# A change to a kernel

A Trainium2 kernel in raw Bass. Each change is traced through the code before it is run; then its result is given, and at the end why.

## The inputs

From the reference program:

~~~python
D_MODEL = 1024
BATCH = 1
SEQ = 1024
DEPTH = 1
DEC_BATCH = 8
DEC_SEQ = 1
PAST_LEN = 8192
PAGE_SIZE = 128
N_META = 16
MIX_WIDTH = D_MODEL
CONV_CH = MIX_WIDTH // 2
CONV_WIDTH = 3
RET_HEADS = 4
QK_DIM = (MIX_WIDTH // 2) // RET_HEADS
V_DIM = (MIX_WIDTH // 2) // RET_HEADS
RET_WIDTH = RET_HEADS * V_DIM
CHUNK = 128
D_FF = 4 * D_MODEL
ROPE_BASE = 10000.0
EPS = 1e-6
IN_WIDTHS = (CONV_CH, CONV_CH, CONV_CH, RET_HEADS * QK_DIM, RET_HEADS * QK_DIM, RET_WIDTH, RET_WIDTH)
IN_TOTAL = sum(IN_WIDTHS)
SPLITS = tuple(int(s) for s in np.cumsum(IN_WIDTHS)[:-1])
kernel_name = "hymba_conv_retention_decode_step"
_drawn_inputs = setup_inputs
def setup_inputs(seed: int = 0) -> dict:
    key = jax.random.key(seed)
    ks = jax.random.split(key, 16)
    f32 = jnp.float32
    return {
        "x_prompt": jax.random.normal(ks[0], (BATCH, SEQ, D_MODEL), f32),
        "x_sample": jax.random.normal(ks[1], (DEC_BATCH, DEC_SEQ, D_MODEL), f32),
        "cache_conv": jax.random.normal(ks[2], (DEPTH, DEC_BATCH, CONV_WIDTH - 1, CONV_CH), f32),
        "state_ret": 0.5 * jax.random.normal(ks[3], (DEPTH, DEC_BATCH, RET_HEADS, QK_DIM, V_DIM), f32),
        "meta_tokens": jax.random.normal(ks[4], (N_META, D_MODEL), f32),
        "norm_mix": 1.0 + 0.02 * jax.random.normal(ks[5], (DEPTH, D_MODEL), f32),
        "w_in": jax.random.normal(ks[6], (DEPTH, D_MODEL, IN_TOTAL), f32) * D_MODEL ** -0.5,
        "conv_w": jax.random.normal(ks[7], (DEPTH, CONV_WIDTH, CONV_CH), f32) * CONV_WIDTH ** -0.5,
        "w_out": jax.random.normal(ks[8], (DEPTH, MIX_WIDTH, D_MODEL), f32) * MIX_WIDTH ** -0.5,
        "norm_mlp": 1.0 + 0.02 * jax.random.normal(ks[9], (DEPTH, D_MODEL), f32),
        "w_up": jax.random.normal(ks[10], (DEPTH, D_MODEL, D_FF), f32) * D_MODEL ** -0.5,
        "w_down": jax.random.normal(ks[11], (DEPTH, D_FF, D_MODEL), f32) * D_FF ** -0.5,
        "norm_final": 1.0 + 0.02 * jax.random.normal(ks[12], (D_MODEL,), f32),
    }
def setup_inputs(seed=0):
    import zlib
    import numpy as np
    out = dict(_drawn_inputs(seed))
    spreads = {}
    factors = {'norm_mlp': 3.573, 'norm_final': 2.859}
    for name, (base, spread) in spreads.items():
        noise = np.random.default_rng([zlib.crc32(name.encode()), seed]).standard_normal(out[name].shape)
        drawn = base * np.exp(spread * noise) if base else spread * noise
        out[name] = __import__('jax').numpy.asarray(drawn.astype(out[name].dtype))
    for name, factor in factors.items():
        out[name] = (out[name] * factor).astype(out[name].dtype)
    return out
~~~

## The kernel

This version passes the check below. Parts that the changes do not touch are left out, as marked.

~~~python
from contextlib import ExitStack
import concourse.bass as bass
import numpy as np
from concourse import mybir
from concourse.alu_op_type import AluOpType as ALU
F32 = mybir.dt.float32
F32R = mybir.dt.float32r
ACT = mybir.ActivationFunctionType
P = 128
D = 1024
META = 16
SEQ = 1024
SAMPLES = 8
PAST = 8192
HEADS = 4
DFF = 4 * D
EPS = 1e-6
DK = 128
KT = D // P
PROMPT = META + SEQ
COLS = PROMPT + SAMPLES
XT = -(-COLS // P)
LAST = COLS - (XT - 1) * P
TAIL = PROMPT - (XT - 1) * P
NT = 3
TW = (COLS - META) // NT
START = [META + TW * t for t in range(NT)]
INUNITS = 6
CH = D // 2
SCALE = float(DK) ** -0.5
U0, C0, B0, Q0, K0, V0, G0 = (4 * i for i in range(7))
GMIX, GMLP, CW, CACHE = 0, KT, 2 * KT, 2 * KT + 12
PROWS = CACHE + SAMPLES * 2 * 4
GAM, GAMP, GAMT, KDEC, KDECT = range(5)
G_IN = 2 * XT
G_HEAD = INUNITS * NT
G_OUT = G_IN + HEADS * G_HEAD
U_IN = 4
U_OUT = U_IN + HEADS * INUNITS
LOADS_OUT = [1 + 2 * HEADS] * 3 + [1]
HALF = (COLS - META) // 2
TQ = HALF // 2
SEQ_OUT = [(n, l) for n in range(KT) for l in ((0, 1) if n < 4 else (1, 0))]
GROUPS = len(SEQ_OUT)
A_OP = ((0, 0), 1, (0, 1), 2, 0, (1, 1), 3)
BANK = (0, 1, 0, 1, 2, 1, 2)
STARTS = (True, True, False, False, True, False, False)
UNITS = DFF // P // 2
LASTU = UNITS - 1
BLOCKS = 8
DN = [(b, n, (0, 1)) for b in range(BLOCKS) for n in range(4 if b < BLOCKS - 1 else 1)] + [(BLOCKS - 1, n, (t,)) for t in range(2) for n in range(1, 4)]
ND = len(DN)
NW = 4 * BLOCKS
FINAL_AT = {(NW, 3): 0, (NW + 1, 0): 1, (NW + 1, 5): 2, (NW + 2, 3): 3}
NORM_AT = {(NW + 1, 1): 0, (NW + 1, 3): 1, (NW + 2, 1): 2, (NW + 2, 6): 3}
def dn_slot(wi):
    return wi - NW + 4 if wi >= NW - 2 else 1 if wi > 4 and wi % 2 else 0
ACC = [[(4, 1), (5, 1), (6, 1), (7, 1)], [(0, 1), (7, 0), (1, 1), (2, 1)], [(0, 0), (3, 1), (1, 0), (2, 0)], [(3, 0), (4, 0), (5, 0), (6, 0)]]
OF_STEP = (None, 1, 0, 3, 3, 2, 1)
FIRST_AT = (2, 3, 4, 6)
def cols(half):
    c0 = META + HALF * half
    return c0, c0 + HALF
def mid_step(n):
    return {0: {4: 0}, 1: {1: 1, 4: 2}, 2: {1: 3, 4: 4}, 3: {1: 5, 4: 6}}[n]
def wide(t, first=0):
    return (first, START[0] + TW) if t == 0 else (START[t], START[t] + TW)
CONV0 = META - 2
def unit_cols(n, t):
    return wide(t) if n < 2 else wide(t, CONV0) if n < 4 else narrow(t)
def narrow(t):
    return START[t], START[t] + TW
WARM = (7, 12)
AHEAD = {}
for _wi in range(5, 10):
    for _i in range(7):
        AHEAD.setdefault(min(28 + (28 * (_wi - 5) + 4 * _i) // 5 + 1, 55), []).append((_wi, _i))
FINAL = [(l, c, c + P) for l in range(2) for c in (0, P)] + [(0, 256, 384), (None, 496, HALF), (0, 384, 496), (1, 256, 384), (1, 384, 496)]
REST = 5
def chunk_step(half):
    return half - 15 if 15 <= half <= 15 + XT else None
def tok(i):
    return P * i, min(P * i + P, COLS)
def program(nc, io):
    ctx = ExitStack()
    with ctx:
        place = [16512]
        def at(name, shape, dt, offset):
            return nc.alloc_sbuf_tensor_at(name, [P, *shape], dt, offset=offset)
        def region(size):
            here = place[0]
            place[0] = here + -(-size // 32) * 32
            assert place[0] <= 229344, place[0]
            return here
        def sem(name):
            return ctx.enter_context(nc.semaphore(name))
# ... lines 97 to 112 left out
        OP = 4 * 4 * HALF
# ... lines 114 to 140 left out
        S = at("S", [P], F32, region(512))
# ... lines 142 to 156 left out
        O_END = o + 4 * OP
        S_LAST = z0 + 4 * OP
        S_NEXT = S_LAST + 4 * 2 * HALF
        assert S_NEXT + 4 * HALF <= ident_at
        OP_HI = (z0, a + 2 * OP, a, y, z0 + 2 * OP, y + 2 * OP, o)
        OP_LO = (z0 + OP, a + 3 * OP, a + OP, y + OP, z0 + 3 * OP, y + 3 * OP, o + OP)
# ... lines 163 to 168 left out
        up_raw = [at(f"up_raw{s}", [2, KT, P], F32, w + 8192 * (1 - s)) for s in range(2)]
        o2 = o + 2 * OP
        SLOT = [w2 + 4096 * i for i in range(4)] + [o2 + 4096 * i for i in range(3)]
        up_hi = [at(f"up_hi{i}", [4, P], F32R, SLOT[i]) for i in range(7)]
        up_lo = [at(f"up_lo{i}", [4, P], F32R, SLOT[i] + 2048) for i in range(7)]
        up_s = [at(f"up_s{i}", [512], F32, p) for i, p in enumerate((S_NEXT, o2 + 12288, O_END, o2 + 12288 + 2176))]
        up_s0 = [up_s[0], at("up_f1", [512], F32, w), at("up_f2", [512], F32, w + 2048), up_s[3]]
        std_row = [at("std_row0", [2, TQ], F32, o2 + 12288), at("std_row1", [2, TQ], F32, O_END)]
        std_col = at("std_col", [12], F32, S_NEXT + 2080)
        h_in = at("h_in", [4, HALF], F32, w)
        dn_raw = [at("dn_raw0", [4, 2, P], F32, w + OP), at("dn_raw1", [4, 2, P], F32, o2 + 12288)]
        dn_s = [at(f"dn_s{i}", [2, P], F32, w + OP + 4096 + 1024 * i if i < 3 else S_NEXT) for i in range(4)]
        assert OP + 4096 + 3072 <= 16384
        a1 = at("a1", [4, HALF], F32, o2)
        def mid_place(par, j, lo):
            at_q = 7 * par + j
            return (OP_LO if lo else OP_HI)[at_q // 2] + OP // 2 * (at_q % 2)
        m_hi = [[at(f"m_hi{p}_{j}", [2, HALF], F32R, mid_place(p, j, 0)) for j in range(7)] for p in range(2)]
        m_lo = [[at(f"m_lo{p}_{j}", [2, HALF], F32R, mid_place(p, j, 1)) for j in range(7)] for p in range(2)]
        m_raw = [[at(f"m_raw{p}_{j}", [2, HALF], F32, mid_place(p, j, 1)) for j in range(7)] for p in range(2)]
        SECOND = [w, w + 2048, w + 4096, w + 6144, w2 + 14336, o2 + OP, region(2048)]
        FREE = [mid_place(0, j, lo) for j in range(7) for lo in range(2)]
        def dn_place(n, i):
            if n == 0:
                return SLOT[i // 2] + 2048 * (i % 2)
            if n == 1:
                return SECOND[i]
            return FREE[(7 * (n - 2) + i) // 2] + 2048 * ((7 * (n - 2) + i) % 2)
# ... lines 197 to 202 left out
        def hid_half(n, l):
            return hid[:, n, META + HALF * l:META + HALF * l + HALF]
        def gain_at(n):
            return prm[:, GMLP + n:GMLP + n + 1]
        def acc(n, which):
            row, half = ACC[n][which]
            return hid[:, row, META + HALF * half:META + HALF * half + HALF]
        h_dram = nc.dram_tensor("h_dram", (P, KT, COLS - META), F32, kind="Internal").ap()
        s_dram = nc.dram_tensor("s_dram", (COLS - META,), F32, kind="Internal").ap()
        r_dram = nc.dram_tensor("r_dram", (COLS - META,), F32, kind="Internal").ap()
        m_dram = nc.dram_tensor("m_dram", (UNITS, P, 7, HALF), F32, kind="Internal").ap()
        pair = [ctx.enter_context(nc.psum_tensor(f"pair{i}", [P, 2, 512], F32)) for i in range(4)]
        bank = [pair[i // 2][:, i % 2, :] for i in range(8)]
        MAIN = bank[0:3]
        O_B, SC_B, KT_B, S_B, SMP_B = bank[3:8]
        XT_B = [(bank[3], bank[4]), (bank[5], bank[6])]
# ... lines 219 to 244 left out
        h_saved = [sem(f"h_saved{n}") for n in range(KT)]
        up_in, up_sums, up_high, up_ready = [sem("up_in0"), sem("up_in1")], sem("up_sums"), sem("up_high"), sem("up_ready")
        up_done, s1_done, x_copied, up_read = sem("up_done"), sem("s1_done"), sem("x_copied"), sem("up_read")
        up_scaled, mid_set, mid_sums = sem("up_scaled"), sem("mid_set"), sem("mid_sums")
        first_saved, rest_saved = [sem(f"first_saved{i}") for i in range(2)], [sem(f"rest_saved{i}") for i in range(2)]
        c22_saved, c21_saved = [sem(f"c22_saved{i}") for i in range(2)], [sem(f"c21_saved{i}") for i in range(2)]
        dn_in, dn_sums, dn_high, dn_ready = [sem("dn_in0"), sem("dn_in1")], sem("dn_sums"), sem("dn_high"), sem("dn_ready")
        dn_done, dn_read = sem("dn_done"), sem("dn_read")
        mid_in, mid_high, mid_ready = [sem(f"mid_in{j}") for j in range(7)], sem("mid_high"), sem("mid_ready")
        h_back, closed, gathered = [sem(f"h_back{i}") for i in range(4)], sem("closed"), sem("gathered")
        fT_done, fsq_done, fstd_done, frstd_done, f_ready = (sem(n) for n in (
            "fT_done", "fsq_done", "fstd_done", "frstd_done", "f_ready"))
        dve_own, passed = sem("dve_own"), sem("passed")
        def stores(passes, parity):
            return 16 * ((passes + 1 - parity) // 2)
        def wait_alone(engine, semaphore, value):
            engine.wait_ge(semaphore, value)
            engine.sem_inc(passed, 1)
        w_in_t = io["w_in"][0].rearrange("(k p) n -> p k n", p=P)
# ... lines 264 to 267 left out
        IN_TILES = [K0, Q0, U0, C0, G0, B0]
        K_ORDER = [k for k in range(KT) if k != HEADS - 1] + [HEADS - 1]
        def raw_loaded_in(h, n):
            return 16 * (2 + n // 3) + 32 * h
        def half_bank(i):
            return bank[BANK[i]]
        def out_pair(gi):
            return pair[gi % 3 if gi < 12 else 3 if gi == 12 else (gi - 1) % 3]
        def final_bank(i):
            return pair[(3, 2, 3, 2, 3, 2, 1, 0, 3)[i]]
        def final_rows(i):
            l, c0, c1 = FINAL[i]
            return (c1 - c0) * (2 if l is None else 1)
        def unit(slot, ktiles):
            return w_raw[:, slot, :].rearrange("p (k n) -> p k n", k=ktiles)
        block = ctx.enter_context(nc.Block())
        @block.sync
        def _(sp):
# ... lines 286 to 300 left out
            def load_v(u):
                sp.dma_start(unit(u, 2), w_in_t[:, 2 * u:2 * u + 2, V0 * P:(V0 + 4) * P]).then_inc(raw_in[u], 16)
# ... lines 303 to 330 left out
            def load_out(n):
                sp.wait_ge(w_ready, U_OUT + n - 1)
                sp.dma_start(unit(n % 2, KT), w_out_t[:, :, P * n:P * n + P]).then_inc(raw_in[n % 2], 16)
            def load_up(u):
                for i in range(2):
                    c0 = P * (u + UNITS * i)
                    sp.dma_start(up_raw[u % 2][:, i, :, :], w_up_t[:, :, c0:c0 + P]).then_inc(up_in[u % 2], 16)
            def save_h(n):
                sp.wait_ge(h_done, 2 * n + 2)
                sp.dma_start(h_dram[:, n, :], hid[:, n, META:COLS]).then_inc(h_saved[n], 16)
            for n in range(KT):
                load_out(n)
# ... lines 343 to 361 left out
            def store_row(q, j):
                which = (0, 6, 2).index(j)
                sp.wait_ge(mid_set, 4 * q + which + 1)
                sp.dma_start(m_dram[q, :, j, :], hid_half(j, 0)).then_inc((first_saved, c22_saved, c21_saved)[which][q % 2], 16)
            def store_sums(q):
                sp.wait_ge(mid_sums, 4 * q + 4)
                sp.dma_start(m_dram[q, :, 3:6, :], hid[:, 3:6, META:META + HALF]).then_inc(rest_saved[q % 2], 16)
                sp.dma_start(m_dram[q, :, 1, :], hid_half(1, 0)).then_inc(rest_saved[q % 2], 16)
            def load_down(wi):
                b, n = wi // 4, wi % 4
                for i in range(2):
                    for j in range(2):
                        c0 = P * (n + 4 * i)
                        sp.dma_start(dn_raw[wi % 2][:, 2 * i + j, :, :], w_down_t[:, 16 * j + 2 * b:16 * j + 2 * b + 2, c0:c0 + P]).then_inc(dn_in[wi % 2], 16)
            def load_mid(m):
                b, j = m // 7, m % 7
                for i in range(2):
                    sp.wait_ge(first_saved[i], stores(2 * b + 2, i))
                    sp.wait_ge(c22_saved[i], stores(2 * b + 2, i))
                    sp.wait_ge(c21_saved[i], stores(2 * b + 2, i))
                    sp.wait_ge(rest_saved[i], 2 * stores(2 * b + 2, i))
                if b:
                    sp.wait_ge(mid_high, m - 6)
                if b == 0:
                    sp.wait_ge(up_done, 7 * LASTU + j // 2 + 1)
                elif b == 1:
                    sp.wait_ge(up_done, 7 * UNITS)
                else:
                    sp.wait_ge(dn_done, 28 * (b - 1))
                sp.dma_start(m_raw[b % 2][j][:, :, :], m_dram[2 * b:2 * b + 2, :, j, :].rearrange("u p c -> p u c")).then_inc(mid_in[j], 16)
            def load_h(n, i):
                which = (1, 0, 3, 2)[i]
                f, l = n + 4 * (which // 2), which % 2
                if n:
                    sp.wait_ge(dn_read, 7 * (n - 1) + FIRST_AT[i])
                sp.dma_start(h_in[:, i, :], h_dram[:, f, HALF * l:HALF * l + HALF]).then_inc(h_back[i], 16)
            sp.wait_ge(up_ready, 7)
            load_up(2)
            for q in range(LASTU):
                store_row(q, 0)
                store_row(q, 6)
                store_row(q, 2)
                if q + 3 < UNITS:
                    sp.wait_ge(up_ready, 7 * q + 14)
                    load_up(q + 3)
# ... lines 407 to 411 left out
            for m in range(1, 5):
                load_mid(m)
            store_row(LASTU, 0)
            load_mid(5)
            load_mid(6)
            sp.wait_ge(up_ready, 7 * UNITS)
            load_down(1)
            store_row(LASTU, 6)
            store_row(LASTU, 2)
            for n in range(KT):
                sp.wait_ge(h_saved[n], 16)
            for i in range(4):
                load_h(0, i)
            load_mid(7)
            load_mid(8)
            for wi in range(NW):
                b, n = wi // 4, wi % 4
                if wi + 2 < NW:
                    sp.wait_ge(dn_ready, 7 * wi + 7)
                    load_down(wi + 2)
                if b == 0 and n < 3:
                    for i in range(4):
                        load_h(n + 1, i)
                if b < BLOCKS - 1:
                    for j in ((2,), (3, 4), (5, 6), ())[n] if b == 0 else ((0, 1, 2), (3, 4), (5, 6), ())[n]:
                        load_mid(7 * (b + 1) + j)
                if wi == 1:
                    store_sums(LASTU)
            sp.wait_ge(dn_done, 7 * (NW - 4))
            sp.dma_start(gain_f[:, :], io["norm_final"].unsqueeze(0).to_broadcast([P, D])).then_inc(gain_in, 16)
            for i, (l, c0, c1) in enumerate(FINAL):
                sp.wait_ge(f_ready, i + 1)
# ... lines 444 to 458 left out
        def _(pool):
            g = nc.gpsimd
            def gain(slot, loaded, gtile, ktiles=KT, k0=0):
                pool.wait_ge(raw_in[slot], loaded)
                wt = unit(slot, ktiles)
                gb = prm[:, gtile + k0:gtile + k0 + ktiles].unsqueeze(2).to_broadcast([P, ktiles, 1024 // ktiles])
                g.tensor_tensor(wt, wt, gb, ALU.mult).then_inc(w_gained, 1)
# ... lines 466 to 474 left out
            def head(h, last):
                for n in range(INUNITS):
# ... lines 477 to 480 left out
                    if n < 2:
                        for t in range(NT):
# ... lines 483 to 485 left out
                            dst = (k_rot, q_rot)[n]
                            g.tensor_tensor(dst[:, a0:a1], rot1[:, s, 0:a1 - a0], rot2[:, s, 0:a1 - a0], ALU.add).then_inc(rot_added, 1)
                    if n == 1:
                        pool.wait_ge(rot_added, 6 * h + 6)
# ... lines 490 to 508 left out
            def residual(n):
                g.tensor_tensor(hid[:, n, META:COLS], x_hi[:, n, META:COLS], x_lo[:, n, META:COLS], ALU.add).then_inc(xs_done, 1)
            def up_sum(u, i):
                raw = up_raw[u % 2]
# ... lines 513 to 524 left out
                if i == 0:
                    g.tensor_tensor(sums[0][:, :], a21, a22, ALU.add).then_inc(up_sums, 1)
                elif i == 1:
                    pool.wait_ge(up_sums, 4 * u + 1)
# ... lines 529 to 547 left out
            def down_sum(wi):
# ... lines 549 to 552 left out
                else:
                    pool.wait_ge(up_ready, 7 * UNITS)
                if wi == 1:
                    pool.wait_ge(mid_ready, 10)
                g.tensor_tensor(dn_s[0][:, :, :], a21, a22, ALU.add).then_inc(dn_sums, 1)
                pool.wait_ge(dn_sums, 4 * wi + 1)
                g.tensor_tensor(dn_s[1][:, :, :], dn_s[0][:, :, :], a11, ALU.subtract).then_inc(dn_sums, 1)
# ... lines 560 to 562 left out
            def down_low(wi, i):
                n = dn_slot(wi)
                src = dn_raw[wi % 2][:, 2 * A_OP[i][0] + A_OP[i][1], :, :] if i in (0, 2, 5) else dn_s[A_OP[i]][:, :, :]
                pool.wait_ge(dn_high, 7 * wi + i + 1)
                g.tensor_tensor(dn_lo[n][i][:, :, :], src, dn_hi[n][i][:, :, :], ALU.subtract).then_inc(dn_ready, 1)
            for wi in range(NW):
                down_sum(wi)
                for i in range(7):
                    down_low(wi, i)
            def close(q):
                b, n, ts = DN[q]
                c0, c1 = TQ * ts[0], TQ * (ts[-1] + 1)
                for which, seen in ((2, 1), (1, 2), (3, 5)):
                    pool.wait_ge(dn_read, 7 * q + (seen if q >= NW else 7))
                    c = acc(n, which)[:, c0:c1]
                    g.tensor_tensor(c, c, a1[:, n, c0:c1], ALU.add).then_inc(closed, 1)
            def gather(n):
                for which in range(4):
                    l = which % 2
                    g.tensor_copy(rest_f[:, n + 4 * (which // 2), 20 * l:20 * l + 20], acc(n, which)[:, 496:HALF]).then_inc(gathered, 1)
            for q in range(NW - 4, ND):
                close(q)
# ... lines 585 to 592 left out
        def _(act):
            s = nc.scalar
            def high(slot, dst_slot, used, dst=w_hi):
                if used is not None:
                    act.wait_ge(main_done, used)
                s.activation(dst[:, dst_slot, :], w_raw[:, slot, :], ACT.Copy).then_inc(w_high, 1)
            act.sem_inc(state_out, 16)
            act.sem_inc(S_out, 16)
            def x_high(i):
                c0, c1 = tok(i)
                for hf in range(2):
                    act.wait_ge(xT_done, 2 * i + hf + 1)
                    src = XT_B[i % 2][hf][:, :].rearrange("p (k c) -> p k c", c=P)[:, :, 0:c1 - c0]
                    s.activation(x_hi[:, 4 * hf:4 * hf + 4, c0:c1], src, ACT.Copy).then_inc(xhi_done, 1)
# ... lines 607 to 645 left out
            def y_high(parts, l):
                c0, c1 = cols(l)
                for k0, k1 in parts:
                    ins = s.activation(y_hi[:, k0:k1, l, :], y_raw[:, k0:k1, c0:c1], ACT.Copy)
                ins.then_inc(yhi_done, 1)
# ... lines 651 to 711 left out
            def square(gi):
                n, l = SEQ_OUT[gi]
                act.wait_ge(h_done, gi + 1)
                if gi == 0:
                    act.wait_ge(S_out, 16 * HEADS + 16)
                if gi > 2:
                    act.wait_ge(ssq_done, gi - 2)
                s.activation(ssq_h[:, l, :] if n == 0 else h_sq[:, :], hid_half(n, l), ACT.Square).then_inc(hsq_done, 1)
            def first_block(k):
                if k:
                    act.wait_ge(t1_done, k)
                s.activation(b_one[:, :], hid_half(k, 0), ACT.Copy, scale=gain_at(k)).then_inc(one_done, 1)
            def op_split(i, k):
# ... lines 725 to 732 left out
                if i in (1, 4):
                    s.activation(b_hi[i][:, k, :], src, ACT.Copy).then_inc(op_high[i], 1)
                else:
                    s.activation(b_hi[i][:, k, :], src, ACT.Copy, scale=gain_at(n)).then_inc(op_high[i], 1)
            def block_split(i):
                act.wait_ge(t3_done if i == 3 else t4_done, 4)
                act.wait_ge(main_done, G_OUT + GROUPS)
                n0 = 0 if i == 3 else 4
                s.activation(b_hi[i][:, :, :], hid[:, n0:n0 + 4, META:META + HALF], ACT.Copy).then_inc(op_high[i], 1)
            def std_rows(t):
                act.wait_ge(sum_done, t + 1)
                if t == 1:
                    act.wait_ge(ssq_done, GROUPS - 2)
                s.activation(std_row[t][0:1, :, :], pair[3][0:1, :, 0:TQ], ACT.Sqrt, scale=1.0 / D, bias=eps[0:1, :]).then_inc(std2_done, 1)
            def up_source(u, i):
                if i in (0, 2, 5):
                    r, c = A_OP[i]
                    return up_raw[u % 2][:, r, 4 * c:4 * c + 4, :]
                return (up_s if u else up_s0)[A_OP[i]][:, :].rearrange("p (k n) -> p k n", n=P)
            def up_split(u, i):
                if u:
                    act.wait_ge(up_done, 7 * (u - 1) + i + 1)
                else:
                    act.wait_ge(main_done, G_OUT + GROUPS - (2 if i < 2 else 0))
                if i in (0, 2, 5):
                    act.wait_ge(up_in[u % 2], 32 * (u // 2 + 1))
                else:
                    act.wait_ge(up_sums, 4 * u + A_OP[i] + 1)
                s.activation(up_hi[i][:, :, :], up_source(u, i), ACT.Copy).then_inc(up_high, 1)
# ... lines 762 to 773 left out
                    op_split(0, n)
                if gi in (2, 4, 6, 8):
                    op_split(4, gi // 2 - 1)
                if n >= 4:
                    op_split(1 if l == 1 else 2, n - 4)
            def down_split(wi, i):
                n = dn_slot(wi)
                if wi == 0:
                    act.wait_ge(up_done, 7 * LASTU + i // 2 + 1)
                elif wi < 5:
                    act.wait_ge(dn_done, 7 * (wi - 1) + i + 1)
                elif wi == 5:
                    act.wait_ge(dn_read, 7 * 4)
                elif n < 2:
                    act.wait_ge(dn_done, 7 * (wi - 2) + i + 1)
                else:
                    act.wait_ge(dn_done, 7 * (NW - 4))
                if i in (0, 2, 5):
                    act.wait_ge(dn_in[wi % 2], 64 * (wi // 2 + 1))
                    src = dn_raw[wi % 2][:, 2 * A_OP[i][0] + A_OP[i][1], :, :]
                else:
                    act.wait_ge(dn_sums, 4 * wi + A_OP[i] + 1)
                    src = dn_s[A_OP[i]][:, :, :]
                s.activation(dn_hi[n][i][:, :, :], src, ACT.Copy).then_inc(dn_high, 1)
            def mid_split(m):
                b, j = m // 7, m % 7
                act.wait_ge(mid_in[j], 16 * (b + 1))
                s.activation(m_hi[b % 2][j][:, :, :], m_raw[b % 2][j][:, :, :], ACT.Copy).then_inc(mid_high, 1)
            def squared(q, which):
                act.wait_ge(up_scaled, 4 * q + which + 1)
                x = (hid_half(0, 0), hid_half(6, 0), hid_half(2, 0), hid_half(3, 1))[which]
                s.activation(x, x, ACT.Square).then_inc(mid_set, 1)
            up_split(0, 2)
            SPLITS = {(0, 0): ((0, 3),), (0, 1): ((0, 4),), (0, 2): ((0, 5),), (0, 3): ((0, 6),), (0, 4): ((1, 0),), (0, 5): ((1, 1), (1, 2), (1, 3)),
                      (0, 6): (), (1, 0): ((1, 4), (1, 5)), (1, 1): ((1, 6), (2, 0)), (1, 2): ((2, 1),), (1, 3): ((2, 2),), (1, 4): ((2, 3), (2, 4))}
            for q in range(UNITS):
                for i in range(7):
                    if i == 0:
# ... lines 812 to 815 left out
                        else:
                            act.wait_ge(t4_done, 1)
                        act.wait_ge(up_done, 7 * q + 1)
                        s.activation(hid_half(0, 1).rearrange("p (t c) -> p t c", c=TQ), pair[0][:, :, 0:TQ], ACT.Copy).then_inc(s1_done, 1)
                        if q == 1:
# ... lines 821 to 824 left out
                    if q == 0 and i == 2:
                        act.wait_ge(up_done, 3)
                        act.wait_ge(op_low[3], 1)
                        s.activation(hid_half(0, 0).rearrange("p (t c) -> p t c", c=TQ), pair[0][:, :, 0:TQ], ACT.Copy).then_inc(x_copied, 1)
# ... lines 829 to 843 left out
                        block_split(3 + 2 * i)
                    if q == 0 and i == 2:
                        for k in range(4):
                            op_split(6, k)
            for q, (b, n, ts) in enumerate(DN):
                for i in range(7):
                    if b < BLOCKS - 1 and i in mid_step(n):
                        mid_split(7 * (b + 1) + mid_step(n)[i])
                    if q < 4:
                        down_split(q + 1, i)
                    elif q < 8:
                        for wi, j in AHEAD.get(7 * q + i, ()):
                            down_split(wi, j)
                    elif q + 2 < NW:
                        down_split(q + 2, i)
                    if q == 0 and i == 3:
                        squared(LASTU, 3)
                    if q == 0 and i == 0:
                        mid_split(6)
            for i in range(len(FINAL)):
# ... lines 864 to 871 left out
        def _(dve):
            d = nc.vector
            def low(slot, dst_slot, high_count, lo=w_lo, hi=w_hi):
                dve.wait_ge(w_high, high_count)
                d.tensor_tensor(lo[:, dst_slot, :], w_raw[:, slot, :], hi[:, dst_slot, :], ALU.subtract).then_inc(w_ready, 1)
# ... lines 877 to 879 left out
            def read_v(i):
                rows = tok(i)[1] - tok(i)[0]
                gi = max(2 * i - 1, 0)
                dve.wait_ge(main_done, gi + 1)
                d.tensor_scalar(v[0:rows, i, :], MAIN[gi % 3][0:rows, :], rstd_x[0:rows, i:i + 1], None, ALU.mult).then_inc(main_read, 1)
            def read_r(i):
                c0, c1 = tok(i)
                gi = 2 * i + 2 if i < XT - 1 else 2 * i + 1
                dve.wait_ge(main_done, gi + 1)
                d.tensor_copy(rstd_b[:, c0:c1], MAIN[gi % 3][:, 0:c1 - c0]).then_inc(main_read, 1)
            def row_rms(i):
                rows = tok(i)[1] - tok(i)[0]
                dve.wait_ge(stdx_done, i + 1)
                d.reciprocal(rstd_x[0:rows, i:i + 1], std_x[0:rows, i:i + 1]).then_inc(rstdx_done, 1)
                dve.wait_ge(rstdx_done, i + 1)
                d.tensor_scalar(diag[0:rows, i % 2, 0:rows], ident[0:rows, 0:rows], rstd_x[0:rows, i:i + 1], None, ALU.mult).then_inc(diag_done, 1)
            dve.wait_ge(ident_in, 16)
            def x_low(i):
                c0, c1 = tok(i)
                for hf in range(2):
                    dve.wait_ge(xhi_done, 2 * i + hf + 1)
                    src = XT_B[i % 2][hf][:, :].rearrange("p (k c) -> p k c", c=P)[:, :, 0:c1 - c0]
                    d.tensor_tensor(x_lo[:, 4 * hf:4 * hf + 4, c0:c1], src, x_hi[:, 4 * hf:4 * hf + 4, c0:c1], ALU.subtract).then_inc(xlo_done, 1)
            for i in range(XT):
                if i != 1:
# ... lines 905 to 927 left out
            OWN = 3
            def retention(h, step):
                if step:
# ... lines 931 to 936 left out
                    else:
                        dve.wait_ge(S_ready, 9 * h + c)
                        d.scalar_tensor_tensor(out=S[:, :], in0=S[:, :], scalar=hsc[:, bass.ds(h, 1), gp:gp + 1].rearrange("p a b -> p (a b)"),
                                               in1=S_B[:, 0:P], op0=ALU.mult, op1=ALU.add).then_inc(S_ready, 1)
                if step < XT:
                    c = step
# ... lines 943 to 945 left out
            def y_low(parts, l, count):
                c0, c1 = cols(l)
                dve.wait_ge(yhi_done, count)
                for k0, k1 in parts:
                    ins = d.tensor_tensor(y_lo[:, k0:k1, c0:c1], y_raw[:, k0:k1, c0:c1], y_hi[:, k0:k1, l, :], ALU.subtract)
                ins.then_inc(ylo_done, 1)
            def head(h, last):
                own = [0]
                def mine(ins):
                    own[0] += 1
                    ins.then_inc(dve_own, 1)
                    dve.wait_ge(dve_own, OWN * h + own[0])
# ... lines 958 to 1018 left out
                            def cw(r):
                                return prm[:, bass.ds(h + (CW + 4 * r), 1)]
                            def cache(r):
                                rows_ = prm[:, CACHE:PROWS].rearrange("p (b r c) -> p r c b", b=SAMPLES, r=2)
                                return rows_[:, r, bass.ds(h, 1), :]
# ... lines 1024 to 1026 left out
                            def cucols(c0, c1):
                                return cu[:, c0:c1].unsqueeze(1)
# ... lines 1029 to 1042 left out
            def halves(x):
                return x.rearrange("p (t c) -> p t c", c=TQ)
            def out_read(gi):
                n, l = SEQ_OUT[gi]
                dve.wait_ge(main_done, G_OUT + gi + 1)
                dve.wait_ge(xs_done, n + 1)
                hc = halves(hid_half(n, l))
                d.tensor_tensor(hc, out_pair(gi)[:, :, 0:TQ], hc, ALU.add).then_inc(h_done, 1)
            def square_sum(gi):
                l = SEQ_OUT[gi][1]
                dve.wait_ge(hsq_done, gi + 1)
                if gi > 2:
                    dve.wait_ge(ssq_done, gi - 2)
                d.tensor_tensor(ssq_h[:, l, :], ssq_h[:, l, :], h_sq[:, :], ALU.add).then_inc(ssq_done, 1)
# ... lines 1057 to 1078 left out
            def op_rest(i, k):
                n = k + 4 if i in (2, 6) else k
                dve.wait_ge(op_high[i], k + 1)
                src = hid_half(n, 1 if i in (1, 4, 6) else 0)
                if i in (1, 4):
                    if i == 4:
                        dve.wait_ge(conv_out, 48)
                    d.tensor_tensor(b_lo[i][:, k, :], src, b_hi[i][:, k, :], ALU.subtract).then_inc(op_low[i], 1)
                else:
                    d.scalar_tensor_tensor(out=b_lo[i][:, k, :], in0=src, scalar=gain_at(n), in1=b_hi[i][:, k, :], op0=ALU.mult, op1=ALU.subtract).then_inc(op_low[i], 1)
            def block_rest(i):
                dve.wait_ge(op_high[i], 1)
                n0 = 0 if i == 3 else 4
                d.tensor_tensor(b_lo[i][:, :, :], hid[:, n0:n0 + 4, META:META + HALF], b_hi[i][:, :, :], ALU.subtract).then_inc(op_low[i], 1)
            def up_low(u, i):
                dve.wait_ge(up_high, 7 * u + i + 1)
                if i in (0, 2, 5):
                    r, c = A_OP[i]
                    src = up_raw[u % 2][:, r, 4 * c:4 * c + 4, :]
                else:
                    src = (up_s if u else up_s0)[A_OP[i]][:, :].rearrange("p (k n) -> p k n", n=P)
                d.tensor_tensor(up_lo[i][:, :, :], src, up_hi[i][:, :, :], ALU.subtract).then_inc(up_ready, 1)
            COMBINES = {2: ((1, 0),), 4: ((1, 1),), 6: ((1, 2),), 8: ((1, 3), (2, 0)), 9: ((3, 0),), 10: ((2, 1),), 11: ((3, 1),), 12: ((2, 2),),
                        13: ((3, 2),), 14: ((2, 3),)}
            RESTS = {0: ((0, 0),), 2: ((0, 1),), 3: ((4, 0),), 4: ((0, 2),), 5: ((4, 1),), 6: ((0, 3),), 7: ((4, 2),), 9: ((4, 3), (1, 0)), 10: ((2, 0),),
# ... lines 1104 to 1126 left out
            def mid_low(m, half):
                b, j = m // 7, m % 7
                dve.wait_ge(mid_high, m + 1)
                d.tensor_tensor(m_lo[b % 2][j][:, half, :], m_raw[b % 2][j][:, half, :], m_hi[b % 2][j][:, half, :], ALU.subtract).then_inc(mid_ready, 1)
            def split(x):
                return x.rearrange("p (t c) -> p t c", c=TQ)
            s1, u2, u3, b12 = (halves(hid_half(row, 1)) for row in range(4))
            b11, b21, b22 = halves(hid_half(0, 0)), halves(hid_half(2, 0)), halves(hid_half(6, 0))
            r_cols = halves(r_all[:, :, :].rearrange("p l c -> p (l c)")[:, 0:HALF]), halves(r_all[:, :, :].rearrange("p l c -> p (l c)")[:, HALF:2 * HALF])
            def scaled(q, which):
                x = (b11, b22, b21, b12)[which]
                src = pair[0][:, :, 0:TQ] if q and which == 0 else x
                if which:
                    dve.wait_ge(up_read, 5 * q + which + 2)
                if q == 0:
                    if which == 0:
                        dve.wait_ge(x_copied, 1)
                    dve.wait_ge(r_in, 16)
                d.scalar_tensor_tensor(out=x, in0=src, scalar=0.0, in1=r_cols[which % 2], op0=ALU.max, op1=ALU.mult).then_inc(up_scaled, 1)
            def mid_sum(q, i):
                c11, t2, c21, t3, t1, t4, c22 = (hid_half(j, 0) for j in range(7))
# ... lines 1148 to 1161 left out
            LOWS = {(0, 0): (), (0, 1): ((0, 4),), (0, 2): (), (0, 3): (), (0, 4): ((0, 6),), (0, 5): ((1, 0), (1, 1)), (0, 6): ((1, 2), (1, 3)),
                    (1, 0): ((1, 4), (1, 5)), (1, 1): ((1, 6), (2, 0)), (1, 2): ((2, 1),), (1, 3): ((2, 2),), (1, 4): ((2, 3), (2, 4))}
            for q in range(UNITS):
                yb, zb = pair[1][:, :, 0:TQ], pair[2][:, :, 0:TQ]
                for i in range(7):
# ... lines 1167 to 1169 left out
                    if i == 1:
                        dve.wait_ge(up_done, 7 * q + 2)
                        dve.wait_ge(s1_done, q + 1)
                        d.tensor_tensor(u2, yb, s1, ALU.add).then_inc(up_read, 1)
                    if i == 2 and q:
                        dve.wait_ge(up_done, 7 * q + 3)
                        dve.wait_ge(first_saved[(q - 1) % 2], 16 * ((q - 1) // 2 + 1))
                        scaled(q, 0)
                    if i == 3:
                        dve.wait_ge(up_done, 7 * q + 4)
                        d.tensor_tensor(u3, yb, s1, ALU.add).then_inc(up_read, 1)
                    if i == 4:
                        dve.wait_ge(up_done, 7 * q + 5)
                        dve.wait_ge(up_read, 5 * q + 2)
                        if q:
                            dve.wait_ge(c22_saved[(q - 1) % 2], 16 * ((q - 1) // 2 + 1))
                        else:
                            dve.wait_ge(op_low[5], 1)
                        d.tensor_tensor(b22, zb, u3, ALU.add).then_inc(up_read, 1)
                    if i == 5:
                        dve.wait_ge(up_done, 7 * q + 6)
                        if q:
                            dve.wait_ge(c21_saved[(q - 1) % 2], 16 * ((q - 1) // 2 + 1))
                        d.tensor_tensor(b21, yb, s1, ALU.add).then_inc(up_read, 1)
                    if i == 6:
                        dve.wait_ge(up_done, 7 * q + 7)
                        d.tensor_tensor(b12, zb, u2, ALU.add).then_inc(up_read, 1)
                    if q == 0 and i == 1:
                        block_rest(3)
# ... lines 1199 to 1220 left out
                    if q == 0 and i == 6:
                        scaled(0, 2)
                        scaled(0, 3)
            def split(x):
                return x.rearrange("p (t c) -> p t c", c=TQ)
            def final_norm(i):
                rows = final_rows(i)
                dve.wait_ge(fstd_done, i + 1)
                d.reciprocal(rstd_f[0:rows, i % 2:i % 2 + 1], std_f[0:rows, i % 2:i % 2 + 1]).then_inc(frstd_done, 1)
                dve.wait_ge(frstd_done, i + 1)
                if i == 0:
                    dve.wait_ge(gain_in, 16)
                if i >= 4:
                    dve.wait_ge(y_stored[i % 4], 16 * (i // 4))
                d.scalar_tensor_tensor(out=y_out[i % 4][0:rows, :].rearrange("p (h c) -> p h c", h=2), in0=final_bank(i)[0:rows, :, :],
                                       scalar=rstd_f[0:rows, i % 2:i % 2 + 1], in1=gain_f[0:rows, :].rearrange("p (h c) -> p h c", h=2),
                                       op0=ALU.mult, op1=ALU.mult).then_inc(f_ready, 1)
            for q, (b, n, ts) in enumerate(DN):
                c0, c1 = TQ * ts[0], TQ * (ts[-1] + 1)
                for i in range(7):
                    src = half_bank(i)[:, 0:TQ].unsqueeze(1) if len(ts) == 1 else pair[BANK[i]][:, :, 0:TQ]
                    dve.wait_ge(dn_done, 7 * q + i + 1)
                    if (b, n) == (0, 2):
                        if i == 1:
                            dve.wait_ge(mid_sums, 4 * UNITS)
                        if i == 2:
                            dve.wait_ge(first_saved[LASTU % 2], stores(UNITS, LASTU % 2))
                        if i == 3:
                            dve.wait_ge(c21_saved[LASTU % 2], stores(UNITS, LASTU % 2))
                        if i == 5:
                            dve.wait_ge(rest_saved[LASTU % 2], 2 * stores(UNITS, LASTU % 2))
                            dve.wait_ge(c22_saved[LASTU % 2], stores(UNITS, LASTU % 2))
                    if i == 0:
                        to = split(a1[:, n, c0:c1])
                    else:
                        to = split(acc(n, OF_STEP[i])[:, c0:c1])
                    if i == 0 and b == 0:
                        d.tensor_copy(to, src).then_inc(dn_read, 1)
                    elif b == 0 and i in (1, 2, 3, 5):
                        k = (1, 2, 3, 5).index(i)
                        dve.wait_ge(h_back[k], 16 * n + 16)
                        d.tensor_tensor(to, src, split(h_in[:, k, :]), ALU.add).then_inc(dn_read, 1)
                    else:
                        if i == 4:
                            dve.wait_ge(dn_read, 7 * q + 4)
                        if q >= NW and i >= 5:
                            dve.wait_ge(closed, 3 * (q - NW + 4) + i - 4)
                        d.tensor_tensor(to, src, to, ALU.add).then_inc(dn_read, 1)
                    if q == 0 and i < 2:
                        mid_low(5 + i, 0)
                        mid_low(5 + i, 1)
                    if q == 0 and i == 2:
                        scaled(LASTU, 3)
                    if q == 1 and i < 4:
                        mid_sum(LASTU, i)
                    if b < BLOCKS - 1:
                        for back in (1, 2):
                            if i - back in mid_step(n):
                                mid_low(7 * (b + 1) + mid_step(n)[i - back], back - 1)
                    if (q, i) in NORM_AT:
                        final_norm(NORM_AT[(q, i)])
            for i in range(4, len(FINAL)):
                final_norm(i)
        @block.tensor
        def _(pe):
            m_ = nc.tensor
            def three(out, pairs, waits=None, middle=None):
                for i, (sh, sl, mh, ml) in enumerate(pairs):
                    if waits and i in waits:
                        pe.wait_ge(*waits[i])
                    m_.matmul(out, sh, mh, start=i == 0, stop=False)
                    m_.matmul(out, sh, ml, start=False, stop=False)
                    ins = m_.matmul(out, sl, mh, start=False, stop=i == len(pairs) - 1)
                    if middle and i == len(pairs) // 2 - 1:
                        middle()
                return ins
            def transposes(i):
                c0, c1 = tok(i)
                rows = c1 - c0
                pe.wait_ge(x_in[i % 3], 16 * (i // 3 + 1) + 16 * (i % 3 == 0) + 16 * (i == XT - 1))
                if i >= 2:
                    pe.wait_ge(xlo_done, 2 * i - 2)
                for k in range(KT):
                    ins = m_.transpose(XT_B[i % 2][k // 4][:, P * (k % 4):P * (k % 4) + rows], x_raw[0:rows, i % 3, P * k:P * k + P], ident[0:rows, 0:rows])
                    if k % 4 == 3:
                        ins.then_inc(xT_done, 1)
# ... lines 1307 to 1323 left out
            def rms_columns(i):
                c0, c1 = tok(i)
                rows = c1 - c0
                gi = 2 * i + 2 if i < XT - 1 else 2 * i + 1
                pe.wait_ge(diag_done, i + 1)
                pe.wait_ge(main_read, gi - 2)
                m_.matmul(MAIN[gi % 3][:, 0:rows], ones[0:rows, :], diag[0:rows, i % 2, 0:rows], start=True, stop=True).then_inc(main_done, 1)
            def keep_warm(n):
                for _ in range(n):
                    m_.matmul(MAIN[2][:, 0:P], ones[:, :], ones[:, :], start=True, stop=True)
# ... lines 1334 to 1347 left out
            def w_pairs(slot, src_hi, src_lo, a0, a1, order=range(KT), width=P, n0=0, hi=w_hi, lo=w_lo):
                return [(hi[:, slot, width * k + n0:width * k + n0 + P], lo[:, slot, width * k + n0:width * k + n0 + P],
                         src_hi[:, k, a0:a1], src_lo[:, k, a0:a1]) for k in order]
# ... lines 1351 to 1387 left out
                            def middle():
                                retention(h, chunk_step(2 * j))
# ... lines 1390 to 1441 left out
            def row_sums(t):
                pe.wait_ge(ssq_done, GROUPS - 2)
                pe.wait_ge(crows_ready, 1)
                if t:
                    pe.wait_ge(std2_done, 1)
                for l in range(2):
                    ins = m_.matmul(pair[3][:, l, 0:TQ], ones[:, :], ssq_h[:, l, TQ * t:TQ * t + TQ], start=True, stop=True)
                ins.then_inc(sum_done, 1)
            for gi in range(GROUPS):
                out_group(gi)
            def product(to, shs, sls, mhs, mls, i):
                last = len(mhs) - 1
                more = not STARTS[i]
                for k in range(len(mhs)):
                    m_.matmul(to, shs[k], mhs[k], start=STARTS[i] and k == 0, stop=False, skip_group_check=more)
                    m_.matmul(to, shs[k], mls[k], start=False, stop=False, skip_group_check=more)
                    ins = m_.matmul(to, sls[k], mhs[k], start=False, stop=k == last, skip_group_check=more)
                return ins
# ... lines 1460 to 1559 left out
_INS = ["x_prompt", "x_sample", "cache_conv", "state_ret", "meta_tokens", "norm_mix", "w_in", "conv_w",
        "w_out", "norm_mlp", "w_up", "w_down", "norm_final"]
_OUTS = {
# ... lines 1563 to 1569 left out
def kernel(**inputs):
# ... lines 1571 to 1578 left out
    for name, a in arrays.items():
        io[name[:-5]] = nc.dram_tensor(name, a.shape, mybir.dt.from_np(a.dtype), kind="ExternalInput").ap()
    for name, shape in _OUTS.items():
        io[name] = nc.dram_tensor(name + "_dram", shape, F32, kind="ExternalOutput").ap()
    io["v_smp"] = nc.dram_tensor("v_smp_dram", (SAMPLES, CH), F32, kind="Internal").ap()
# ... lines 1584 to 1587 left out
~~~

## The check

Each version is built for the chip and then run in the instruction-level simulator with its race detector on. The run must end, and the outputs must be finite and agree with the reference within bounds. A version can fail by a data race, a semaphore race, a deadlock, NaN or inf, wrong values, a read of memory that it has not written, or a refusal by the build. The simulator fills memory that was never written with NaN and refuses most reads of bytes that still belong to an earlier tile.

## Change 1, to the kernel above

~~~diff
--- before.py
+++ after.py
@@ -54,7 +54,7 @@
 FINAL_AT = {(NW, 3): 0, (NW + 1, 0): 1, (NW + 1, 5): 2, (NW + 2, 3): 3}
 NORM_AT = {(NW + 1, 1): 0, (NW + 1, 3): 1, (NW + 2, 1): 2, (NW + 2, 6): 3}
 def dn_slot(wi):
-    return wi - NW + 4 if wi >= NW - 2 else 1 if wi > 4 and wi % 2 else 0
+    return wi - NW + 4 if wi >= NW - 2 else wi % 2
 ACC = [[(4, 1), (5, 1), (6, 1), (7, 1)], [(0, 1), (7, 0), (1, 1), (2, 1)], [(0, 0), (3, 1), (1, 0), (2, 0)], [(3, 0), (4, 0), (5, 0), (6, 0)]]
 OF_STEP = (None, 1, 0, 3, 3, 2, 1)
 FIRST_AT = (2, 3, 4, 6)
@@ -72,9 +72,10 @@
     return START[t], START[t] + TW
 WARM = (7, 12)
 AHEAD = {}
-for _wi in range(5, 10):
+for _wi in range(1, 6):
     for _i in range(7):
-        AHEAD.setdefault(min(28 + (28 * (_wi - 5) + 4 * _i) // 5 + 1, 55), []).append((_wi, _i))
+        AHEAD.setdefault(min((28 * (_wi - 1) + 4 * _i) // 5 + 1, 27), []).append((_wi, _i))
+RES = [(r % 4, r // 4) for r in range(16)]
 FINAL = [(l, c, c + P) for l in range(2) for c in (0, P)] + [(0, 256, 384), (None, 496, HALF), (0, 384, 496), (1, 256, 384), (1, 384, 496)]
 REST = 5
 def chunk_step(half):
@@ -175,7 +176,7 @@
         up_s0 = [up_s[0], at("up_f1", [512], F32, w), at("up_f2", [512], F32, w + 2048), up_s[3]]
         std_row = [at("std_row0", [2, TQ], F32, o2 + 12288), at("std_row1", [2, TQ], F32, O_END)]
         std_col = at("std_col", [12], F32, S_NEXT + 2080)
-        h_in = at("h_in", [4, HALF], F32, w)
+        h_in = at("h_in", [2, HALF], F32, S_LAST)
         dn_raw = [at("dn_raw0", [4, 2, P], F32, w + OP), at("dn_raw1", [4, 2, P], F32, o2 + 12288)]
         dn_s = [at(f"dn_s{i}", [2, P], F32, w + OP + 4096 + 1024 * i if i < 3 else S_NEXT) for i in range(4)]
         assert OP + 4096 + 3072 <= 16384
@@ -251,7 +252,7 @@
         dn_in, dn_sums, dn_high, dn_ready = [sem("dn_in0"), sem("dn_in1")], sem("dn_sums"), sem("dn_high"), sem("dn_ready")
         dn_done, dn_read = sem("dn_done"), sem("dn_read")
         mid_in, mid_high, mid_ready = [sem(f"mid_in{j}") for j in range(7)], sem("mid_high"), sem("mid_ready")
-        h_back, closed, gathered = [sem(f"h_back{i}") for i in range(4)], sem("closed"), sem("gathered")
+        h_back, h_added, closed, gathered = [sem(f"h_back{i}") for i in range(2)], sem("h_added"), sem("closed"), sem("gathered")
         fT_done, fsq_done, fstd_done, frstd_done, f_ready = (sem(n) for n in (
             "fT_done", "fsq_done", "fstd_done", "frstd_done", "f_ready"))
         dve_own, passed = sem("dve_own"), sem("passed")
@@ -389,12 +390,13 @@
                 else:
                     sp.wait_ge(dn_done, 28 * (b - 1))
                 sp.dma_start(m_raw[b % 2][j][:, :, :], m_dram[2 * b:2 * b + 2, :, j, :].rearrange("u p c -> p u c")).then_inc(mid_in[j], 16)
-            def load_h(n, i):
-                which = (1, 0, 3, 2)[i]
+            def load_h(r):
+                n, which = RES[r]
                 f, l = n + 4 * (which // 2), which % 2
-                if n:
-                    sp.wait_ge(dn_read, 7 * (n - 1) + FIRST_AT[i])
-                sp.dma_start(h_in[:, i, :], h_dram[:, f, HALF * l:HALF * l + HALF]).then_inc(h_back[i], 16)
+                sp.wait_ge(h_saved[f], 16)
+                if r > 1:
+                    sp.wait_ge(h_added, r - 1)
+                sp.dma_start(h_in[:, r % 2, :], h_dram[:, f, HALF * l:HALF * l + HALF]).then_inc(h_back[r % 2], 16)
             sp.wait_ge(up_ready, 7)
             load_up(2)
             for q in range(LASTU):
@@ -418,10 +420,6 @@
             load_down(1)
             store_row(LASTU, 6)
             store_row(LASTU, 2)
-            for n in range(KT):
-                sp.wait_ge(h_saved[n], 16)
-            for i in range(4):
-                load_h(0, i)
             load_mid(7)
             load_mid(8)
             for wi in range(NW):
@@ -429,9 +427,8 @@
                 if wi + 2 < NW:
                     sp.wait_ge(dn_ready, 7 * wi + 7)
                     load_down(wi + 2)
-                if b == 0 and n < 3:
-                    for i in range(4):
-                        load_h(n + 1, i)
+                if 6 <= wi < 22:
+                    load_h(wi - 6)
                 if b < BLOCKS - 1:
                     for j in ((2,), (3, 4), (5, 6), ())[n] if b == 0 else ((0, 1, 2), (3, 4), (5, 6), ())[n]:
                         load_mid(7 * (b + 1) + j)
@@ -780,10 +777,8 @@
                 n = dn_slot(wi)
                 if wi == 0:
                     act.wait_ge(up_done, 7 * LASTU + i // 2 + 1)
-                elif wi < 5:
-                    act.wait_ge(dn_done, 7 * (wi - 1) + i + 1)
-                elif wi == 5:
-                    act.wait_ge(dn_read, 7 * 4)
+                elif wi == 1:
+                    act.wait_ge(up_done, 7 * UNITS)
                 elif n < 2:
                     act.wait_ge(dn_done, 7 * (wi - 2) + i + 1)
                 else:
@@ -850,8 +845,6 @@
                     if b < BLOCKS - 1 and i in mid_step(n):
                         mid_split(7 * (b + 1) + mid_step(n)[i])
                     if q < 4:
-                        down_split(q + 1, i)
-                    elif q < 8:
                         for wi, j in AHEAD.get(7 * q + i, ()):
                             down_split(wi, j)
                     elif q + 2 < NW:
@@ -1257,9 +1250,7 @@
                     if i == 0 and b == 0:
                         d.tensor_copy(to, src).then_inc(dn_read, 1)
                     elif b == 0 and i in (1, 2, 3, 5):
-                        k = (1, 2, 3, 5).index(i)
-                        dve.wait_ge(h_back[k], 16 * n + 16)
-                        d.tensor_tensor(to, src, split(h_in[:, k, :]), ALU.add).then_inc(dn_read, 1)
+                        d.tensor_copy(to, src).then_inc(dn_read, 1)
                     else:
                         if i == 4:
                             dve.wait_ge(dn_read, 7 * q + 4)
@@ -1277,6 +1268,12 @@
                         for back in (1, 2):
                             if i - back in mid_step(n):
                                 mid_low(7 * (b + 1) + mid_step(n)[i - back], back - 1)
+                    if i == 3 and 6 <= q < 22:
+                        r = q - 6
+                        c = acc(RES[r][0], RES[r][1])
+                        dve.wait_ge(h_back[r % 2], 16 * (r // 2) + 16)
+                        dve.wait_ge(dn_read, 7 * (q - 1))
+                        d.tensor_tensor(c, c, h_in[:, r % 2, :], ALU.add).then_inc(h_added, 1)
                     if (q, i) in NORM_AT:
                         final_norm(NORM_AT[(q, i)])
             for i in range(4, len(FINAL)):
~~~

### Trace

1. Hunks in order. `dn_slot` becomes `wi % 2` below NW-2 = 30. `AHEAD` now covers wi 1..5 over positions 1..27, and `RES` is new. `h_in` becomes [2, HALF] at S_LAST instead of [4, HALF] at w. `h_back` shrinks to two semaphores and `h_added` is new. `load_h(r)` gets new waits, and the prologue loads with their `h_saved` waits go. The sync loop loads at 6 <= wi < 22. `down_split` waits change for wi 1..5. The ACT loop uses AHEAD for q < 4. In block 0 the vector engine copies instead of adding, and a late add follows at i == 3 for q 6..21.

2. Sizes: COLS = 1048, HALF = 516, TQ = 258, OP = 8256, UNITS = 16. `h_in` takes 2*516*4 = 4128 bytes, and S_NEXT = S_LAST + 4128, so it ends where `dn_s[3]` and `up_s[0]` begin. The semaphore count falls by one.

3. Slot 1 is now written from wi = 1. Its places are w..w+8192, w2+14336, o2+8256 and a private region. Earlier printed holders are `up_raw[1]` (w), `up_f1`/`up_f2`, `up_lo[3]` (w2+14336) and `up_hi[6]`/`up_lo[6]` (from o2+8192). The new wait is `act.wait_ge(up_done, 7 * UNITS)` = 112: every up product has finished, and its operands needed the splits that read the raw tiles. `a1` ends at o2+8256 and `dn_raw[0]` starts at w+8256; neither overlaps. The old `h_in` at w has gone. Clear.

4. Reuse: `down_split(wi, i)` waits for `dn_done` 7*(wi-2)+i+1. For wi = 2, i = 0 that is 1, the step that read slot 0 for wi = 0. For wi = 5, i = 6 it is 28. For wi = 29 (slot 1), i = 0, it is 190, step 0 of q = 27. The low part follows `dn_high`, so it is ordered too.

5. Is issue order still wi-major, as `dn_high` counting in `down_low` needs? Positions for wi = 1: 1,1,2,3,4,5,5. For wi = 2: 6,7,8,9,9,10,11. For wi = 3: 12,13,13,14,15,16,17. For wi = 4: 17,18,19,20,21,21,22. For wi = 5: 23,24,25,25,26,27,27. Position 17 lists (3,6) before (4,0). At q = 4 the other branch takes wi = 6, and q = 29 takes 31. Every weight appears once, in order.

6. Can ACT block on itself? (5,6) at position 27 waits for `dn_done` 28, which needs weights up to wi = 3, issued by position 17. `mid_split(13)` is at position 25, ahead of (5,2). For wi = 1 the wait is on the up phase alone. `mid_split(7)` at position 4 waits on a load issued before the sync loop. No cycle here.

7. Sync loop: `load_h(r)` at wi = r + 6 waits for `h_added` >= r - 1, meaning adds 0..r-2, the latest at q = wi - 2. Those need weights up to wi - 2 and mid loads issued at earlier wi. Conversely the vector wait at q needs the sync engine at wi = q, thus `dn_ready` 7q + 7, whose splits run at ACT q - 2 for q >= 6. An earlier `load_mid` in that loop waits at most for `dn_done` 28*b with 4b <= q - 1. That chain ends.

8. `h_in` slots: r = 0 and 1 fill slots 0 and 1. r = 2 waits for `h_added` 1, so add 0 has read slot 0. r = 15 waits for 14, so add 13 has read slot 1. The add waits for 16*(r//2)+16, which is 16, 16, 32 and finally 128, with one load at a time per semaphore. There are no competing increments.

9. Which residual goes where? Formerly step 1 took which 1, step 2 which 0, step 3 which 3 and step 5 which 2, matching OF_STEP, with f = n + 4*(which//2) and l = which % 2. The new load uses the same f and l, and the add targets `acc(n, which)`. RES lists all 16 pairs once. Each target is first written by the block-0 copy, so no residual is lost or doubled. Shapes are [P, 516] on both sides, all in SBUF except the copies, whose PSUM source the vector engine may read.

10. Removing the block-0 `h_back` wait also drops the proof that saving h had finished reading `hid`. The copies at q = 0 write rows 4..7, half 1, and q = 1 writes (7,0). Does anything else order `save_h`? `block_split(5)` copies `hid[:, 4:8, META:META + HALF]` without a gain after `t4_done` 4, so those rows already hold values combined in place. Each save reads both halves of a row under one semaphore, hence the combined write must follow it. `block_rest(5)` waits for `op_high[5]`, carrying that order to the vector engine. The combine lines are partly left out; the printed use of the rows supports this inference but does not show the wait.

11. Other holders of the accumulators: q = 2 retains waits for `mid_sums`, `first_saved`, `c21_saved`, `rest_saved` and `c22_saved`, before the writes to rows 0..6 half 0 and (3,1). The half-1 reads for operand 6 pass through `op_rest`, behind `op_high[6]`. None of these depended on `h_back`.

12. Read before add: at q = 6, r = 0, n = 0, last written at q = 4. `dve.wait_ge(dn_read, 7 * (q - 1))` = 35 covers all of q = 4. At q = 21, r = 15, n = 3, last written at 19; 140 covers it.

13. Read after add: the next access is at q = 8 (step 2 for which 0), with no wait on `h_added`. The h_back chain covers add 0 only at q = 8, i = 3, which is later. However, q = 7, i = 4 waits for `dn_read` 7*7+4 = 53, reached by vector instructions issued after the add at q = 6, i = 3. The Trainium skill's PSUM page calls the VectorE queue strict FIFO, and its VectorE page says a same-engine read-after-write hazard is removed by a semaphore or one intervening op; here many ops and a completed later increment intervene. `y_low` likewise puts its increment only on the last of several vector instructions. The ordering holds.

14. What else occupies S_LAST? Declarations there are left out. `r_all` has exactly this size, and would be the latest plausible reader: `scaled(LASTU, 3)` at q = 0, i = 2. ACT waits for its `up_scaled` in `squared(LASTU, 3)` before `down_split(6)`, which leads through `dn_high` and `dn_ready` 49 to the first `load_h`. That reader would be finished.

15. DRAM: each `load_h` waits for `h_saved[f]` >= 16. The new summation order changes only fp32 rounding.

16. No fault was found. The riskiest access is the late in-place residual add, ordered before by `dve.wait_ge(dn_read, 7 * (q - 1))` and after by the `dn_read` wait at i == 4 of the following q. Unseen tenants of S_LAST and the unseen save wait are the remaining doubt. The forecast is a pass.

Verdict before the run: it passes the check (chance of passing: 80 in 100).

### Result

The version passed the check. It also gave the right result on a Trainium2 chip.

## Why change 1 passed

A near version deadlocked:

~~~text
DeadlockException: Deadlock detected!
simulate(): machine quiescent with 42 timeline(s) still parked — deadlock:
  core 0 I-12826: parked on SemWait { wait: SyncWait { sync_type: semaphore, id: 230, ant_name: Some("dn_read"), wait_mode: sem_ge_imm, wait_value: Some(36), wait_reg: None }, receive_overhead_ns: 29 }
  core 0 I-1926: parked on SemWait { wait: SyncWait { sync_type: semaphore, id: 227, ant_name: Some("dn_high"), wait_mode: sem_ge_imm, wait_value: Some(47), wait_reg: None }, receive_overhead_ns: 35 }
~~~

From that version to this one (the hunks that bear on the fault; 3 others are left out):

~~~diff
--- before.py
+++ after.py
@@ -395,7 +395,7 @@
                 f, l = n + 4 * (which // 2), which % 2
                 sp.wait_ge(h_saved[f], 16)
-                if r:
-                    sp.wait_ge(h_added, r)
-                sp.dma_start(h_in[:, :], h_dram[:, f, HALF * l:HALF * l + HALF]).then_inc(h_back, 16)
+                if r > 1:
+                    sp.wait_ge(h_added, r - 1)
+                sp.dma_start(h_in[:, r % 2, :], h_dram[:, f, HALF * l:HALF * l + HALF]).then_inc(h_back[r % 2], 16)
             sp.wait_ge(up_ready, 7)
             load_up(2)
@@ -428,6 +428,6 @@
                     sp.wait_ge(dn_ready, 7 * wi + 7)
                     load_down(wi + 2)
-                if 3 <= wi < 19:
-                    load_h(wi - 3)
+                if 6 <= wi < 22:
+                    load_h(wi - 6)
                 if b < BLOCKS - 1:
                     for j in ((2,), (3, 4), (5, 6), ())[n] if b == 0 else ((0, 1, 2), (3, 4), (5, 6), ())[n]:
~~~

The place most easily broken is the sync engine's in-order queue, where `load_h` stands ahead of `load_mid`. In the near version `load_h(wi - 3)` waited for `h_added` >= r. At wi = 4, r = 1, that needs add 0. The near version's add line is left out; in the version that passed it stands at q = 6, and the message shows that it had not come by q = 4, i = 5. `load_mid(14)` follows it in the same trip, so it was never issued. On ACT, `mid_split(14)` at q = 4, i = 4 waits for `mid_in[0]` and stands before `down_split(6, 4)`. So `dn_high` stops at 46.

The message fits exactly: I-1926 is parked on `dn_high` 47, the wait of `down_low(6, 4)`. The vector engine stops in `mid_low(14, 0)` after q = 4, i = 5, with `dn_read` at 34. I-12826, parked on `dn_read` 36, is likely a tensor-engine wait whose line is left out. That add never comes.

Now `if 6 <= wi < 22:` with `sp.wait_ge(h_added, r - 1)` asks for the add at q = wi - 2, whose mid and weight loads were issued in earlier trips. Two `h_in` slots allow the weaker wait. The rule comes from the code: a wait must not need work queued behind it on the same engine. The pass was seen in the simulator and on a chip.

The trace in hindsight. Step 7 decided it: the latest add needed is at q = wi - 2, and the mid loads it needs were issued at earlier wi. Steps 5 and 6 support it; the AHEAD positions recount as stated. Step 10 rested on left-out combine lines and no printed wait for the saves. Step 14 guessed that `r_all` could share S_LAST; its placement is not printed. The simulator run met no race or unwritten read at these places, and the chip run gave the right result, so those doubts did not come true, though the unseen lines stay unseen.

To carry over. When prefetch loads with a reuse wait are put into an in-order issuing loop, find the trip that satisfies each wait and check that nothing it needs is issued later in the same loop, the loads just after the wait included.
